# A change to a kernel

A Trainium2 kernel in Tile. Each change is traced through the code before it is run; then its result is given, and at the end why.

## The inputs

From the reference program:

~~~python
D_MODEL = 2048
BATCH = 1
SEQ = 256
DEPTH = 2
GRID_W = 64
CTX_LEN = 256
MIX = D_MODEL
N_MIXERS = 4
BR = MIX // N_MIXERS
S5_GSIZE = 16
S5_GROUPS = BR // S5_GSIZE
S5_STATE = 64
HY_ORDER = 2
HY_EMB = 33
HY_BANDS = (HY_EMB - 1) // 2
HY_FFN = 64
HY_SHORT = 3
HY_FAST_DECAY = 0.3
HY_SLOW_DECAY = 1.5
HY_TARGET = 1e-2
RET_HEADS = 4
RET_DK = BR // RET_HEADS
RET_DV = BR // RET_HEADS
RET_CHUNK = 128
GLA_HEADS = 4
GLA_KW = BR // 2
GLA_DK = GLA_KW // GLA_HEADS
GLA_DV = BR // GLA_HEADS
GLA_LR = 16
GLA_TAU = 16.0
GLA_CHUNK = 64
ROPE_BASE = 10000.0
EPS = 1e-6
SEGMENTS = (
    ('s5_u', BR), ('s5_g', BR),
    ('hy_x', 3 * BR), ('hy_g', BR),
    ('ret_q', RET_HEADS * RET_DK), ('ret_k', RET_HEADS * RET_DK), ('ret_v', BR), ('ret_g', BR),
    ('gla_q', GLA_KW), ('gla_k', GLA_KW), ('gla_v', BR), ('gla_lr', 2 * GLA_LR), ('gla_g', BR),
)
SEG_NAMES = tuple(name for name, _ in SEGMENTS)
IN_W = sum(size for _, size in SEGMENTS)
F32 = jnp.float32
~~~

The reference program's inputs, by name, type and shape:

~~~text
x: float32 [1, 256, 2048]
c: float32 [1, 2048]
ctx: float32 [1, 256, 2048]
c_ctx: float32 [2048]
norm_w: float32 [2, 2048]
ada_w: float32 [2, 2048, 6144]
ada_b: float32 [2, 6144]
w_in: float32 [2, 2048, 6688]
w_out: float32 [2, 2048, 2048]
s5_a_re: float32 [2, 2, 32, 64]
s5_a_im: float32 [2, 2, 32, 64]
s5_log_dt: float32 [2, 2, 32]
s5_b_re: float32 [2, 2, 32, 64, 16]
s5_b_im: float32 [2, 2, 32, 64, 16]
s5_c_re: float32 [2, 2, 32, 16, 64]
s5_c_im: float32 [2, 2, 32, 16, 64]
s5_d: float32 [2, 512]
s5_glu_w: float32 [2, 512, 512]
s5_glu_b: float32 [2, 512]
hy_conv_w: float32 [2, 3, 1536]
hy_conv_b: float32 [2, 1536]
hy_w1: float32 [2, 33, 64]
hy_b1: float32 [2, 64]
hy_f1: float32 [2, 64]
hy_w2: float32 [2, 64, 64]
hy_b2: float32 [2, 64]
hy_f2: float32 [2, 64]
hy_w3: float32 [2, 64, 64]
hy_b3: float32 [2, 64]
hy_f3: float32 [2, 64]
hy_w4: float32 [2, 64, 2048]
hy_bias: float32 [2, 2, 512]
ret_norm_w: float32 [2, 512]
gla_gate_w: float32 [2, 2, 16, 256]
gla_gate_b: float32 [2, 2, 256]
gla_norm_w: float32 [2, 512]
final_norm_w: float32 [2048]
~~~

## The kernel

This version passes the check below. Parts that the changes do not touch are left out, as marked.

~~~python
import math
from contextlib import ExitStack
import numpy as np
import concourse.bass as bass
import concourse.tile as tile
from concourse import mybir
from concourse._compat import with_exitstack
F32 = mybir.dt.float32
F32R = mybir.dt.float32r
I32 = mybir.dt.int32
AF = mybir.ActivationFunctionType
OP = mybir.AluOpType
PSUM = bass.MemoryType.PSUM
DRAM = bass.MemoryType.DRAM
D = 2048
KT = D // 128
IN_W = 6688
LC = 256
T = 512
OFF = {'s5_u': 0, 's5_g': 512, 'hy_x': 1024, 'hy_g': 2560, 'ret_q': 3072, 'ret_k': 3584, 'ret_v': 4096,
       'ret_g': 4608, 'gla_q': 5120, 'gla_k': 5376, 'gla_v': 5632, 'gla_lr': 6144, 'gla_g': 6176}
EPS = 1e-6
MAGIC = 12582912.0
# ... lines 24 to 28 left out
PI = float(np.nextafter(np.float32(math.pi), np.float32(0)))
def constants():
    f8 = np.float64
    c = {}
    c['ident'] = np.eye(128)
    c['ones'] = np.ones((128, 128))
    m = np.arange(256, dtype=f8)
    w = 2 * np.pi * (m + 0.5) / 512
# ... lines 37 to 59 left out
    for h in range(4):
        g = 1.0 - 2.0 ** (-5.0 - h)
        d = s[None, :] - s[:, None]
        ll = g ** np.abs(d) + (d == 0)
        cl = g ** (256 + d) + g ** (256 - d)
        rm[h, 0] = ll.reshape(2, 128, 256).transpose(1, 0, 2)
        rm[h, 1] = cl.reshape(2, 128, 256).transpose(1, 0, 2)
    c['rmask'] = rm * 128 ** -0.5
    inv = 10000.0 ** (-np.arange(32, dtype=f8) / 32)
    pos = np.arange(256)
    al = np.concatenate([(pos // 64)[:, None] * inv, (pos % 64)[:, None] * inv], axis=-1)
    ac = pos[:, None] * (10000.0 ** (-np.arange(64, dtype=f8) / 64))
    ang = np.concatenate([ac, al], 0).T
    c['rope'] = np.stack([np.concatenate([np.cos(ang)] * 2, 0), np.concatenate([-np.sin(ang), np.sin(ang)], 0)], 1)
    sm = np.ones((128, 512))
    sm[:, ::64] = 0
    c['smask'] = sm
    s64 = np.arange(64)
    gm = np.stack([s64[:, None] <= s64[None, :], s64[:, None] >= s64[None, :]], 1)
    c['qidx'] = np.broadcast_to(np.arange(64, dtype=f8), (128, 64))
    md = np.zeros((128, 16))
    for q in range(4):
        md[q * 32:q * 32 + 16] = np.eye(16)
    c['mdiag'] = md
    c = {k: np.ascontiguousarray(v, dtype=np.float32) for k, v in c.items()}
    c['gmask'] = np.ascontiguousarray(np.concatenate([gm, gm], 0).astype(np.int32))
    return c
STAGES = (0, 1, 2, 4, 6, 8)
GRP, GRP0 = 4, 2
MARK = lambda label: None
LAST = ['']
def mark(label):
    LAST[0] = label
    MARK(label)
class Net:
    def __init__(self, ctx, tc, I, C):
        self.tc, self.nc, self.I, self.C = tc, tc.nc, I, C
        nc = tc.nc
        self.kp = ctx.enter_context(tc.tile_pool(name="kp", bufs=1))
        self.sm = ctx.enter_context(tc.tile_pool(name="sm", bufs=2))
        self.tp = ctx.enter_context(tc.tile_pool(name="tp", bufs=2))
        self.ps = ctx.enter_context(tc.tile_pool(name="ps", bufs=4, space=PSUM))
        self.dr = ctx.enter_context(tc.tile_pool(name="dr", bufs=2, space=DRAM))
        self.wp = ctx.enter_context(tc.tile_pool(name="wp", bufs=4))
        self.hp = ctx.enter_context(tc.tile_pool(name="hp", bufs=32))
        kp = self.kp
        self.K = {}
        for k in ('ident', 'ones', 'qidx', 'mdiag', 'gmask'):
            a = C[k]
            t = kp.tile(list(a.shape), I32 if k == 'gmask' else F32, name="c_" + k)
            nc.scalar.dma_start(t, a)
            self.K[k] = t
        self.eps = kp.tile([128, 1], F32, name="eps")
        nc.vector.memset(self.eps, EPS)
        self.hpi = kp.tile([128, 1], F32, name="hpi")
        nc.vector.memset(self.hpi, math.pi / 2)
        self.bg = iter(())
        self.cur = 'A'
    def t2(self):
        return self.tp.tile([128, 512], F32, name="m" + self.cur, tag="m" + self.cur, bufs=NM[self.cur])
    def trt(self):
        return self.tp.tile([128, 512], F32, name="tr", tag="tr", bufs=NTR)
    def hs(self, dt=F32R):
        return self.hp.tile([128, 512], dt, name="hs", tag="hs", bufs=32)
    def const2(self, ap):
        t = self.t2()
        n = 1
        for d in ap.shape[1:]:
            n *= d
        v = t[:ap.shape[0], :n]
        if len(ap.shape) > 2:
            ap = ap.rearrange("p a b -> p (a b)")
        self.nc.scalar.dma_start(v, ap)
        return v
    def pm(self):
        return self.ps.tile([128, 512], F32, name="p" + self.cur, tag="p" + self.cur, bufs=2)
    def pj(self):
        return self.ps.tile([128, 512], F32, name="pj", tag="pj", bufs=3)
    def cp(self, out, in_, eng='s'):
        if eng == 's':
            self.nc.scalar.copy(out, in_)
        elif eng == 'v':
            self.nc.vector.tensor_copy(out, in_)
        else:
            self.nc.gpsimd.tensor_copy(out, in_)
    def tt(self, out, a, b, op, eng='v'):
        (self.nc.vector if eng == 'v' else self.nc.gpsimd).tensor_tensor(out, a, b, op=op)
    def mul(self, out, a, b, eng='v'):
        self.tt(out, a, b, OP.mult, eng)
    def add(self, out, a, b, eng='v'):
        self.tt(out, a, b, OP.add, eng)
    def sub(self, out, a, b, eng='v'):
        self.tt(out, a, b, OP.subtract, eng)
    def stt(self, out, in0, scalar, in1, op0=OP.mult, op1=OP.add):
        self.nc.vector.scalar_tensor_tensor(out, in0, scalar, in1, op0=op0, op1=op1)
    def mm(self, out, lhsT, rhs, start=True, stop=True):
        self.nc.tensor.matmul(out, lhsT, rhs, start=start, stop=stop)
    def tr(self, out, in_):
        p = in_.shape[0]
        self.nc.tensor.transpose(out, in_, self.K['ident'][:p, :p])
    def reduce_2pi(self, r, x, n):
        nc = self.nc
        nc.vector.tensor_scalar(n, x, 1.0 / (2 * math.pi), MAGIC, op0=OP.mult, op1=OP.add)
        nc.vector.tensor_scalar(n, n, MAGIC, None, op0=OP.subtract)
        self.stt(r, n, -C1, x)
        self.stt(r, n, -C2, r)
        self.stt(r, n, -C3, r)
        nc.vector.tensor_scalar(r, r, PI, -PI, op0=OP.min, op1=OP.max)
    def exp_acc(self, out, x, n, r, ni):
        nc = self.nc
        nc.vector.tensor_scalar(out, x, -104.0, 89.0, op0=OP.max, op1=OP.min)
        x = out
        nc.vector.tensor_scalar(n, x, 1.0 / math.log(2.0), MAGIC, op0=OP.mult, op1=OP.add)
        nc.vector.tensor_scalar(n, n, MAGIC, -127.0, op0=OP.subtract, op1=OP.max)
        nc.vector.tensor_scalar(n, n, 128.0, None, op0=OP.min)
        self.stt(r, n, -L1, x)
        self.stt(r, n, -L2, r)
        nc.vector.tensor_scalar(out, r, 1.0 / 5040, None, op0=OP.mult)
        for k in (720, 120, 24, 6, 2, 1):
            self.stt(out, out, 1.0 / k, r, op0=OP.add, op1=OP.mult)
        nc.vector.tensor_scalar(n, n, 127.0, None, op0=OP.add)
        self.cp(ni, n, 'v')
        nc.vector.tensor_scalar(ni, ni, 23, None, op0=OP.logical_shift_left)
        self.stt(out, out, 1.0, ni.bitcast(F32), op0=OP.add, op1=OP.mult)
    def rsqrt_mean(self, r, ss, n, c0=0, g=1):
        r, ss = (x.rearrange("p (g c) -> p g c", g=g)[:, :, c0:] for x in (r, ss))
        self.nc.scalar.activation(r, ss, AF.Sqrt, bias=self.eps[:r.shape[0]], scale=1.0 / n)
        self.nc.vector.reciprocal(r, r)
    VEC = {'norm_w': (0, 16), 'glu_b': (16, 4), 'conv_w': (20, 36), 'conv_b': (56, 12), 'hy_bias': (68, 8),
           'ret_norm': (76, 4), 'gla_norm': (80, 4), 'gate_b': (84, 4)}
    def vectors(self, i):
        nc, I = self.nc, self.I
        rows = self.t2()[:, :128]
        src = {'norm_w': I['norm_w'][i], 'glu_b': I['s5_glu_b'][i], 'conv_w': I['hy_conv_w'][i].rearrange("a b -> (a b)"),
               'conv_b': I['hy_conv_b'][i], 'hy_bias': I['hy_bias'][i].rearrange("a b -> (a b)"),
               'ret_norm': I['ret_norm_w'][i], 'gla_norm': I['gla_norm_w'][i],
               'gate_b': I['gla_gate_b'][i].rearrange("a b -> (a b)")}
        for k, (o, n) in self.VEC.items():
            nc.scalar.dma_start(rows[o:o + n], src[k].rearrange("(n p) -> n p", p=128))
        p = self.pm()
        self.tr(p[:, :88], rows[:88])
        v = self.sm.tile([128, 88], F32, name="vec")
        self.cp(v, p[:, :88])
        return v
    def gla(self, i, v, qd, kd_, vd, lrs, lat_only, y_cb):
        mark(f'gla{i}')
        nc, K = self.nc, self.K
        pl = self.pm()
# ... lines 208 to 211 left out
        gw = self.t2()[:32].rearrange("p (d f) -> p d f", d=2)
        nc.gpsimd.memset(gw, 0.0)
        for d in range(2):
            nc.scalar.dma_start(gw[d * 16:(d + 1) * 16, d, :], self.I['gla_gate_w'][i, d])
        smask = self.const2(self.C['smask'])
        t = self.t2()
        nc.gpsimd.memset(t, 0.0)
        bd = t.rearrange("p (d h t) -> p d h t", d=2, h=2)
        tts = (2, 3) if lat_only else (0, 1, 2, 3)
        lo = 256 if lat_only else 0
        gbo = self.VEC['gate_b'][0]
        for ct in range(2):
# ... lines 224 to 227 left out
            for a in range(2):
                nc.sync.dma_start(vt[a].rearrange("p (t c) -> p t c", t=2),
                                  vd[a * 256:(a + 1) * 256, ct * 256:(ct + 1) * 256].rearrange("(t p) c -> p t c", p=128))
            vv = lambda t, h2: vt[t // 2][:, (t % 2) * 256 + h2 * 128:(t % 2) * 256 + (h2 + 1) * 128]
            QS, KS, QI, SLOT = {}, {}, {}, {}
            for d in range(2):
# ... lines 234 to 243 left out
                if d == 0:
                    nc.vector.tensor_tensor_scan(b, smask, m, initial=0.0, op0=OP.mult, op1=OP.add)
                else:
                    nc.vector.tensor_tensor_scan(b[:, ::-1], smask, m[:, ::-1], initial=0.0, op0=OP.mult, op1=OP.add)
                bv = b.rearrange("p (c t) -> p c t", t=64)
                ref, last = (31, 63) if d == 0 else (32, 0)
# ... lines 250 to 259 left out
                dec = self.sm.tile([128, 8], F32, name="dec")
# ... lines 261 to 271 left out
                S = [self.t2(), self.t2()]
# ... lines 273 to 291 left out
            ss = self.sm.tile([128, 8], F32, name="gss")
            o = {}
            for t in tts:
# ... lines 295 to 301 left out
                for h2 in range(2):
                    for d in range(2):
                        for c2 in range(2):
                            cs = slice(c2 * 64, (c2 + 1) * 64)
                            nc.vector.copy_predicated(bd[cs, d, h2, cs], K['gmask'][cs, d, :], pav[h2][cs, d, :])
                at = self.t2()
                atv = at[:, :256].rearrange("p (h t) -> p h t", h=2)
# ... lines 309 to 311 left out
                for h2 in range(2):
                    po = self.pm()
                    hs = slice(h2 * 64, (h2 + 1) * 64)
                    hc = slice(0, 128)
                    todo = [(c2, 2 * t + c2, d) for c2 in range(2) for d in range(2) if 2 * t + c2 in SLOT[d]]
                    self.mm(po[:, hc], atv[:, h2, :], vv(t, h2), start=True, stop=not todo)
                    for n, (c2, c, d) in enumerate(todo):
                        self.mm(po[c2 * 64:(c2 + 1) * 64, hc], QI[d][hs, c * 64:(c + 1) * 64], SLOT[d][c][hs],
                                start=False, stop=n == len(todo) - 1 or todo[n + 1][0] != c2)
                    o[t, h2] = oo[:, (t % 2) * 256 + h2 * 128:(t % 2) * 256 + (h2 + 1) * 128]
                    self.norm_part(po[:, hc], o[t, h2], ss[:, h2 * 4 + t:h2 * 4 + t + 1])
# ... lines 323 to 325 left out
    def norm_part(self, po, o, ss):
        j = self.sm.tile([128, 128], F32, name="junk")
        self.nc.scalar.activation(j, po, AF.Square, accum_out=ss)
        self.cp(o, po)
    def norm_out(self, o, r, lo, h, y_cb):
        p = self.pm()
        for n, x in enumerate(o):
            self.nc.vector.tensor_scalar(x, x, r[:, n:n + 1], None, op0=OP.mult)
            self.tr(p[:, lo + n * 128:lo + (n + 1) * 128], x)
        y_cb(h, p)
    def ret(self, qd, kd, vd, lat_only, y_cb):
        mark(f'ret{int(lat_only)}')
        nc = self.nc
        cosT, sinT = self.t2(), self.t2()
# ... lines 340 to 343 left out
        for h in range(4):
# ... lines 345 to 369 left out
            ss = self.sm.tile([128, 4], F32, name="rss")
# ... lines 371 to 389 left out
    def hy_filters(self, i):
        nc, I, K = self.nc, self.I, self.K
        mark(f'hyf{i}')
        sv = self.sm.tile([128, 6], F32, name="hyv", bufs=1)
# ... lines 394 to 418 left out
        nc, I, K = self.nc, self.I, self.K
# ... lines 420 to 471 left out
    def hy_conv(self, v, ct, p, lat_only):
        nc = self.nc
        wo, bo = self.VEC['conv_w'][0], self.VEC['conv_b'][0]
        w = [v[:, wo + j * 12 + ct:wo + j * 12 + ct + 1] for j in range(3)]
        x = self.trt()
        n = 256 if lat_only else 512
        nc.scalar.activation(x[:, :n], p[:, :n], AF.Identity, bias=v[:, bo + ct:bo + ct + 1], scale=w[1])
        xs, pv = (a[:, :n].rearrange("p (s t) -> p s t", t=256) for a in (x, p))
        self.stt(xs[:, :, 1:], pv[:, :, :-1], w[0], xs[:, :, 1:])
        self.stt(xs[:, :, :-1], pv[:, :, 1:], w[2], xs[:, :, :-1])
        return x
    def hyena(self, i, v, kfd, xd, lat_only, y_cb):
# ... lines 484 to 494 left out
        for o in range(2):
            for s in range(ns):
# ... lines 497 to 510 left out
                Y = {}
# ... lines 512 to 553 left out
    def cmul(self, orr, oi, ar, ai, br, bi, t1, t2, eng=('v', 'v')):
        e0, e1 = eng
        self.mul(orr, ar, br, e0)
        self.mul(t1, ai, bi, e0)
        self.sub(orr, orr, t1, e0)
        self.mul(oi, ar, bi, e1)
        self.mul(t2, ai, br, e1)
        self.add(oi, oi, t2, e1)
    def s5_params(self, i):
        mark(f's5par{i}')
        nc, I, K = self.nc, self.I, self.K
        P = {}
# ... lines 566 to 569 left out
        ld = self.sm.tile([32, 2], F32, name="s5ld", bufs=1)
# ... lines 571 to 576 left out
        sa, sb, sc = (self.t2().rearrange("p (k g) -> p k g", g=32) for _ in range(3))
        a_re, a_im, dt, lam, mag, th, r, n, sn, cs, den, t1, co_re, co_im, nr, t8 = (sa[:, k] for k in range(16))
        prm = self.sm.tile([128, 2, 32], F32, name="s5prm", bufs=1)
# ... lines 580 to 618 left out
        py, px = (self.t2().rearrange("p (r g t) -> p r g t", r=2, t=8) for _ in range(2))
        lo, hi = slice(0, 64), slice(64, 128)
        for ri, w in ((0, pr), (1, pi)):
            up = lambda h, s: w[h, s].rearrange("p t g -> p g t")
            self.cp(py[lo, ri], up(lo, slice(0, 8)), 'v')
            self.cp(py[hi, ri], up(hi, slice(7, None, -1)), 'v')
# ... lines 625 to 632 left out
        cbr = self.sm.tile([128, 33, 16], F32, name="cbr", bufs=1)
        cbi = self.sm.tile([128, 33, 16], F32, name="cbi", bufs=1)
        nc.vector.memset(cbr[:, 32], 0.0)
        nc.vector.memset(cbi[:, 32], 0.0)
        bc = lambda x: x[:, :, None].to_broadcast([128, 32, 16])
        g3 = lambda x: x.rearrange("p (g i) -> p g i", i=16)
        t3, t4 = self.t2(), self.t2()
        self.cmul(cbr[:, :32], cbi[:, :32], g3(braw[0]), g3(braw[1]), bc(co_re), bc(co_im), g3(t3), g3(t4))
        P['cb'] = (cbr, cbi)
        dq = self.sm.tile([128, 8], F32, name="s5d", bufs=1)
# ... lines 643 to 649 left out
        for k in ('s5_c_re', 's5_c_im'):
# ... lines 651 to 659 left out
            self.cp(y, p)
            P['c'].append(y.rearrange("p (g o) -> p g o", o=16))
        return P
    def s5_gen(self, i, P, hb):
        mark(f's5gen{i}')
        nc, K = self.nc, self.K
        g0 = hb * 4
        gs = slice(g0, g0 + 4)
        v4 = lambda x: x.rearrange("p (g o t) -> p g o t", g=4, o=16)
        bo = lambda x: x[:, gs, :, None].to_broadcast([128, 4, 16, 8])
        bt = lambda x: x[:, gs, None, :].to_broadcast([128, 4, 16, 8])
        ta, tb = self.t2(), self.t2()
        wr, wi, xr, xi = (self.t2() for _ in range(4))
# ... lines 673 to 702 left out
        self.add(kcv[:, 7], kcv[:, 7], pv[0][:, 0])
        self.stt(kcv[:, 7], K['mdiag'], P['dq'][:, hb:hb + 1], kcv[:, 7])
        kd = self.dr.tile([128, 240], F32, name="kd")
        nc.sync.dma_start(kd, kc[:, :240])
        M = self.t2()
        for q in range(4):
            src = bass.AP(tensor=kd.tensor, offset=kd.offset + q * 32 * 240, ap=[[240, 16], [16, 8], [1, 128]])
            nc.sync.dma_start(M[:, q * 128:(q + 1) * 128], src)
        Ws = []
        for x in (xr, xi):
# ... lines 713 to 716 left out
            self.cp(w, p)
            Ws.append(w)
        t1, snp, rho = (self.t2() for _ in range(3))
        ang, cs = t1[:, :256], t1[:, 256:]
        sn = snp[:, :256]
        v = lambda x: x.rearrange("p (g q) -> p g q", q=64)
        self.mul(v(ang), K['qidx'][:, None, :].to_broadcast([128, 4, 64]), P['ph'][:, gs, None].to_broadcast([128, 4, 64]), 'g')
        self.reduce_2pi(ang, ang, snp[:, 256:])
        nc.scalar.activation(sn, ang, AF.Sin)
        nc.scalar.activation(ang, ang, AF.Abs)
        nc.scalar.activation(cs, ang, AF.Sin, scale=-1.0, bias=self.hpi)
        nc.gpsimd.tensor_scalar(snp[:, 256:], sn, -1.0, 0.0, op0=OP.mult, op1=OP.add)
        rv = rho.rearrange("p (r g q) -> p r g q", r=2, q=64)
        for r in range(2):
            self.cp(rv[:, r], P['rho'][:, gs, None].to_broadcast([128, 4, 64]), 'g')
        nc.gpsimd.memset(rho.rearrange("p (a q) -> p a q", q=64)[:, :, 0:1], 0.0)
        return dict(M=M, Ws=Ws, Wy=Wy, snp=snp, cs=cs, rho=rho)
    def s5_run(self, u, G, lat_only, y):
        mark(f's5run{int(lat_only)}')
        nc = self.nc
        p = self.pm()
        for q in range(4):
            uq = u[:, q * 64:(q + 1) * 64]
            ur = uq.rearrange("p (s c) -> p s c", s=2)[:, :, ::-1]
            for ri in range(2):
# ... lines 742 to 744 left out
                self.mm(o[64:].rearrange("p (s c) -> p s c", s=2), w[:, 64:], ur)
        r2 = lambda x: x.rearrange("p (r f) -> p r f", r=2)
        csb = G['cs'][:, None, :].to_broadcast([128, 2, 256])
        snb = r2(G['snp'])
# ... lines 749 to 753 left out
        c = self.t2()
        nc.vector.tensor_tensor_scan(c, G['rho'], a, initial=0.0, op0=OP.mult, op1=OP.add)
        self.mul(r2(a), r2(c), csb)
        self.mul(r2(b), r2(c)[:, ::-1], snb, 'g')
        g = self.t2()
        gv, av, bv = (x.rearrange("p (a q) -> p a q", q=64) for x in (g, a, b))
        lo, hi = slice(0, 64), slice(64, 128)
        nc.gpsimd.memset(gv[lo, :, 0:1], 0.0)
        self.sub(gv[lo, :, 1:64], av[lo, :, 0:63], bv[lo, :, 0:63])
        if not lat_only:
            nc.gpsimd.memset(gv[hi, :, 31:32], 0.0)
            self.sub(gv[hi, :, 30::-1], av[hi, :, 0:31], bv[hi, :, 0:31])
        self.sub(gv[hi, :, 63:31:-1], av[hi, :, 31:63], bv[hi, :, 31:63])
        py = self.pm()
# ... lines 768 to 783 left out
    def s5_store_u(self, ud):
        def f(ct, p):
            x = self.trt()
            self.cp(x.rearrange("p (t q) -> p t q", t=8)[:, ::-1], p.rearrange("p (q t) -> p t q", t=8))
            self.nc.sync.dma_start(ud[ct * 8:(ct + 1) * 8].rearrange("g (i t) q -> (g i) (t q)", t=8), x)
        return f
    def s5_mix(self, i, P, v, ud, lat_only, y_cb):
        nc, I = self.nc, self.I
        nq = 32 if lat_only else 64
        yd = self.dr.tile([32, 128, nq], F32, name=f"yd{i}", bufs=1)
        for b in range(4):
            U = self.t2()
            nc.sync.dma_start(U.rearrange("p (g q) -> p g q", g=8), ud[b * 8:(b + 1) * 8].rearrange("g p q -> p g q"))
            y = self.t2()
            for h in range(2):
                G = self.s5_gen(i, P, 2 * b + h)
                self.s5_run(U[:, h * 256:(h + 1) * 256], G, lat_only, y[:, h * 4 * nq:(h + 1) * 4 * nq])
            nc.sync.dma_start(yd[b * 8:(b + 1) * 8].rearrange("g p q -> p g q"), y[:, :8 * nq].rearrange("p (g q) -> p g q", g=8))
        mark(f's5glu{i}')
        g = []
        n = 8 * nq
        gb = self.VEC['glu_b'][0]
        for ct in range(4):
            y = self.t2()
            nc.sync.dma_start(y[:, :n], yd[ct * 8:(ct + 1) * 8].rearrange("g (o t) q -> (g o) (t q)", t=8))
            nc.scalar.activation(y[:, :n], y[:, :n], AF.Gelu_apprx_tanh)
            g.append(y)
        w = []
        for k in range(4):
            x = self.t2()
            nc.sync.dma_start(x, I['s5_glu_w'][i, k * 128:(k + 1) * 128])
            w.append(x)
        for ct in range(4):
            p = self.pm()
# ... lines 818 to 821 left out
            o = self.t2()
            tq = lambda x: x[:, :n].rearrange("p (t q) -> p t q", t=8)
            self.mul(o[:, :n].rearrange("p (q t) -> p t q", t=8), tq(g[ct]), tq(s))
            y_cb(ct, o)
    def s5_test(self, i, v, u_src, lat_only, wo):
        ud = self.dr.tile([32, 128, 64], F32, name="ud")
        for ct in range(4):
            x = u_src(ct)
            p = self.pm()
            self.nc.vector.tensor_copy(p, x)
            self.s5_store_u(ud)(ct, p)
        def cb(ct, o):
            p = self.pm()
            lo = 256 if lat_only else 0
            self.cp(p[:, lo:], o[:, :512 - lo])
            wo(ct, p)
        P = self.s5_params(i)
        self.s5_mix(i, P, v, ud, lat_only, cb)
    def split(self, hi, lo, x):
        self.nc.scalar.copy(hi, x)
        self.nc.vector.tensor_tensor(lo, x, hi.bitcast(F32), op=OP.subtract)
    def raw(self):
        return self.wp.tile([128, 2, 272], F32, name="raw", tag="raw", bufs=NRAW)
    def whl(self, tag):
        return self.wp.tile([128, 2, 272], F32R, name=tag, tag=tag, bufs=NHL)
    def wpart(self, src, r0, c0, w, step=True):
        raw = self.raw()[:, :, :w]
        self.nc.sync.dma_start(raw, src[r0:r0 + 256, c0:c0 + w].rearrange("(k p) c -> p k c", p=128))
        hi, lo = self.whl('whi')[:, :, :w], self.whl('wlo')[:, :, :w]
        self.split(hi, lo, raw)
        if step:
            self.step()
        return hi, lo
    def step(self, n=1):
        lab = LAST[0]
        for _ in range(n):
            next(self.bg, None)
        mark(lab)
    def proj_part(self, W, kq, c0, ps, t0, first, last, step=True):
        hi, lo = self.wpart(W, kq * 256, c0, 256, step)
        for j in range(2):
            cs = slice(j * 128, (j + 1) * 128)
            o = ps[j][:, t0:]
            for k in range(2):
                xh, xl = self.hh[kq * 2 + k][:, t0:], self.hl[kq * 2 + k][:, t0:]
                self.mm(o, hi[:, k, cs], xh, start=first and k == 0, stop=False)
                self.mm(o, hi[:, k, cs], xl, start=False, stop=False)
                self.mm(o, lo[:, k, cs], xh, start=False, stop=last and k == 1)
    def proj_t(self, W, c0, ncol, t0, cb):
        mark(f'pt{int(t0 > 0)}@{c0}')
        for a in range(0, ncol, 256):
            ps = [self.pj(), self.pj()]
            for kq in range(8):
                self.proj_part(W, kq, c0 + a, ps, t0, kq == 0, kq == 7)
            for j in range(2):
                cb(a // 128 + j, ps[j])
    def proj_n(self, W, c0, w, toks, cb, banks=None, order=range(8), step=True):
        mark(f'pn{len(toks)}@{c0}')
        per = 512 // w
        banks = [b() for b in banks or [self.pj] * (-(-len(toks) // per))]
        for nq, kq in enumerate(order):
            hi, lo = self.wpart(W, kq * 256, c0, w, step)
            for n, t in enumerate(toks):
                tk = slice(t * 128, (t + 1) * 128)
                o = banks[n // per][:, n % per * w:(n % per + 1) * w]
                for k in range(2):
                    kk = kq * 2 + k
                    mm = lambda a, b, start, stop: self.nc.tensor.matmul(o, a, b, start=start, stop=stop, skip_group_check=per > 1)
                    mm(self.hh[kk][:, tk], hi[:, k], nq == 0 and k == 0 and n % per == 0, False)
                    mm(self.hh[kk][:, tk], lo[:, k], False, False)
                    mm(self.hl[kk][:, tk], hi[:, k], False, nq == 7 and k == 1)
        for n, t in enumerate(toks):
            cb(t, banks[n // per][:, n % per * w:(n % per + 1) * w])
    def silu_c(self):
        nc = self.nc
        sc = self.kp.tile([128, KT, 32], F32, name="sc")
        nc.vector.memset(sc, 0.0)
        c2 = self.kp.tile([128, 2, KT], F32, name="c2")
        nc.sync.dma_start(c2[:, 0], self.I['c'].rearrange("b (p k) -> p (b k)", k=KT))
        nc.sync.dma_start(c2[:, 1], self.I['c_ctx'].rearrange("(p k) -> p k", k=KT))
        nc.scalar.activation(sc[:, :, 0:2], c2.rearrange("p v k -> p k v"), AF.Silu)
        self.sc = sc
    def ada(self, i, cols, n, group, done):
        nc = self.nc
        w = n // 2
        p = self.ps.tile([128, 512], F32, name="pa", tag="pa", bufs=1)[:, :w]
        src = self.I['ada_w'][i].rearrange("(p k) c -> p k c", k=KT)
        wl = min(n, 512)
        nk = 512 // wl
        loads = [(k, s, a) for k in range(0, KT, nk) for s in range(2) for a in range(0, n, wl)]
        todo = []
        for m, (k, s, a) in enumerate(loads):
            mark(f'ada{i}')
            x = self.raw().rearrange("p a b -> p (a b)")[:, :512].rearrange("p (k c) -> p k c", k=nk)
            nc.sync.dma_start(x, src[:, k:k + nk, cols[s] + a:cols[s] + a + wl])
            for dk in range(nk):
                for b in range(0, wl, w):
                    todo.append((2 * s + (a + b) // w, k + dk, x[:, dk, b:b + w]))
            if (m + 1) % group == 0:
                for j, kk, xx in todo:
                    self.mm(p[j * 32:(j + 1) * 32], self.sc[:, kk], xx, start=kk == 0, stop=kk == KT - 1)
                todo = []
            if m < len(loads) - 1:
                yield
        r = self.sm.tile([128, 512], F32, name="adr", bufs=1)[:, :w]
        self.cp(r, p)
        done(r)
        yield
    def ada_cols(self, r, adab, k0, m):
        n = r.shape[1] // 128
        p = self.ps.tile([128, 512], F32, name="pa", tag="pa", bufs=1)
        for s in range(n):
            self.tr(p[:, s * 128:(s + 1) * 128], r[:, s * 128:(s + 1) * 128])
        pv = p[:, :n * 128].rearrange("p (s j w) -> p j s w", s=n, w=32)
        for sec in range(2):
            b = adab[:, sec * 16 + k0:sec * 16 + k0 + 2 * n].rearrange("p (j s) -> p j s", s=n)[:, :, :, None].to_broadcast([128, 2, n, 2])
            mv = m[:, sec, k0:k0 + 2 * n].rearrange("p (j s) v -> p j s v", s=n)
            self.add(mv, pv[:, 2 * sec:2 * sec + 2, :, 0:2], b)
    def ada_feat(self, i, f0, n, m, adab, group=GRP):
        return self.ada(i, (f0, 2048 + f0), n, group, lambda r: self.ada_cols(r, adab, f0 // 128, m))
    def ada_gate(self, i):
        def done(r):
            self.nc.sync.dma_start(self.gd[i], r)
        return self.ada(i, (4096, 5120), 1024, GRP, done)
    def gate_row(self, i, v, j):
        nc = self.nc
        x, b = self.t2(), self.t2()
        nc.sync.dma_start(x, self.gd[i][j * 32 + v].partition_broadcast(128))
        nc.sync.dma_start(b, self.I['ada_b'][i, 4096 + j * 512:4096 + (j + 1) * 512].partition_broadcast(128))
        self.add(x, x, b, 'g')
        return x
    def adab_cols(self, i):
        rows = self.t2()[:48, :128]
        self.nc.scalar.dma_start(rows, self.I['ada_b'][i].rearrange("(n p) -> n p", p=128))
        p = self.pm()
        self.tr(p[:, :48], rows)
        b = self.sm.tile([128, 48], F32, name="adab")
        self.cp(b, p[:, :48], 'v')
        return b
    def sumsq(self, ss, n, x):
        j = self.trt()[:, :x.shape[1]]
        self.nc.scalar.activation(j, x, AF.Square, accum_out=ss[:, n:n + 1])
    def rstd(self, ss):
        nt = ss.shape[1]
        s = self.sm.tile([128, 4], F32, name="xs1")[:, :nt]
        self.nc.vector.reduce_sum(s, ss, axis=mybir.AxisListType.X)
        r = self.sm.tile([128, 4], F32, name="xrs")[:, :nt]
        self.rsqrt_mean(r, s, D)
        return r
    def rrow(self, rs):
        p = self.pm()
        for t in range(4):
            d = self.sm.tile([128, 128], F32, name="junk")
            self.nc.vector.tensor_scalar(d, self.K['ident'], rs[:, t:t + 1], None, op0=OP.mult)
            self.mm(p[:, t * 128:(t + 1) * 128], self.K['ones'], d)
        x = self.t2()
        self.cp(x, p)
        return x
    def warm_sqrt(self, ss):
        j = self.sm.tile([128, 1], F32, name="warm")
        self.nc.scalar.activation(j, ss[:, 0, 0:1], AF.Sqrt, bias=self.eps, scale=1.0 / D)
    def make_h(self, k, x, m, vec, rrow):
        mark('makeh')
        nc = self.nc
        a = self.sm.tile([128, 2], F32, name="acol", bufs=4)
        self.stt(a, m[:, 1, k], 1.0, vec[:, k:k + 1].to_broadcast([128, 2]), op0=OP.add, op1=OP.mult)
        f = self.trt()
        halves = ((1, slice(0, 256)), (0, slice(256, 512)))
        for v, ts in halves:
            self.stt(f[:, ts], x[:, ts], a[:, v:v + 1], rrow[:, ts], op0=OP.mult, op1=OP.mult)
        hi, lo = self.hs(), self.hs()
        for v, ts in halves:
            b = m[:, 0, k, v:v + 1]
            nc.scalar.activation(hi[:, ts], f[:, ts], AF.Identity, bias=b)
            self.stt(lo[:, ts], f[:, ts], b, hi[:, ts].bitcast(F32), op0=OP.add, op1=OP.subtract)
        self.hh.append(hi)
        self.hl.append(lo)
    def y_put(self, lat):
        lo = 256 if lat else 0
        self.ys = self.dr.tile([16, 128, 512], F32, name="ys")
        def put(k, x):
            self.nc.sync.dma_start(self.ys[k, :, :512 - lo], x[:, :512 - lo])
        def y_from_psum(base):
            def f(h, p):
                x = self.t2()
                self.cp(x[:, lo:], p[:, lo:])
                put(base + h, x[:, lo:])
            return f
        return put, y_from_psum
    def spill(self, dst, t0, scale=None):
        def f(j, p):
            x = self.trt()
            if scale:
                self.nc.scalar.mul(x[:, t0:], p[:, t0:], scale)
            else:
                self.cp(x[:, t0:], p[:, t0:])
            self.nc.sync.dma_start(dst[j * 128:(j + 1) * 128, t0:], x[:, t0:])
        return f
    def spill_n(self, dst, c0, w):
        def f(t, p):
            x = self.trt()
            self.cp(x[:, :w], p[:, :w])
            self.nc.sync.dma_start(dst[t * 128:(t + 1) * 128, c0:c0 + w], x[:, :w])
        return f
    def dram(self, name, a, b):
        return self.dr.tile([a, b], F32, name=name)
    def qk_units(self, lat):
        lo = 256 if lat else 0
        self.ud, self.gq, self.gk = self.dr.tile([32, 128, 64], F32, name="ud"), self.dram("gq", 256, 512), self.dram("gk", 256, 512)
        self.rq, self.rk = self.dram("rq", 512, 512), self.dram("rk", 512, 512)
        return [('s5_u', 512, 0, self.s5_store_u(self.ud)), ('gla_q', 256, lo, self.spill(self.gq, lo, 0.125)),
                ('gla_k', 256, 0, self.spill(self.gk, 0)), ('ret_q', 512, lo, self.spill(self.rq, lo)),
                ('ret_k', 512, 0, self.spill(self.rk, 0))]
    def layer0_qk(self, xT, m, adab, vec, rrow, between):
        W = self.I['w_in'][0]
        units = [(OFF[n] + a, a // 128, cb) for n, w, _, cb in self.qk_units(False) for a in range(0, w, 256)]
        part = {}
        bounds = STAGES
        stage = lambda f: self.ada_feat(0, bounds[f] * 256, (bounds[f + 1] - bounds[f]) * 256, m, adab, 1 if f == 0 else GRP0)
        for _ in stage(0):
            pass
        last = len(bounds) - 2
        for f in range(last + 1):
            kqs = range(bounds[f], bounds[f + 1])
# ... lines 1046 to 1048 left out
            if f < last:
                self.bg = stage(f + 1)
                steps = (bounds[f + 2] - bounds[f + 1]) * 16 // (len(units) * len(kqs))
            between(f)
            for n, (c0, j0, cb) in enumerate(units):
                bank = self.pj if n % 2 == 0 else self.pm
                self.cur = 'B'
                ps = [bank(), bank()]
                mark(f'qk{f}')
                for kq in kqs:
                    self.proj_part(W, kq, c0, ps, 0, kq == kqs[0], kq == kqs[-1], False)
                    self.step(steps)
                for j in range(2):
                    if f == 0:
                        part[n, j] = self.t2()
                        self.cp(part[n, j], ps[j])
                    else:
                        self.add(part[n, j], part[n, j], ps[j])
                    if f == last:
                        cb(j0 + j, part[n, j])
            for _ in self.bg:
                pass
    def layer(self, i, vec, P, kfd, before_gates):
        nc, I = self.nc, self.I
        lat = i == 1
        W = I['w_in'][i]
# ... lines 1075 to 1078 left out
        if lat:
            units = self.qk_units(lat)
            proj = lambda k: self.proj_t(W, OFF[units[k][0]], *units[k][1:])
            proj(0)
        self.cur = 'A'
# ... lines 1084 to 1089 left out
        def ev(t, p):
            x = self.trt()
            self.cp(x[:, :240], p[:, :240])
            nc.sync.dma_start(vd[t * 128:(t + 1) * 128, 272:], x[:, :240])
            x = self.sm.tile([128, 32], F32, name="lrn", bufs=4)
            self.cp(x, p[:, 240:272], 'v')
            lrs[t] = x
# ... lines 1097 to 1110 left out
        def hx(j, p):
            x = self.hy_conv(vec, j, p[:, lo:], lat)
            nc.sync.dma_start(xd[j * 128:(j + 1) * 128, :n], x[:, :n])
        self.proj_t(W, OFF['hy_x'], 1536, lo, hx)
        self.cur = 'B'
        self.hyena(i, vec, kfd, xd, lat, lambda ct, o: put(4 + ct, o))
        self.cur = 'A'
        before_gates()
        y = {}
        def gate(base, nv):
            def f(j, p):
                s = self.trt()
                nc.scalar.activation(s[:, :n], p[:, lo:], AF.Silu)
                o = y[base + j] = self.t2()
                o = o[:, :n]
                nc.sync.dma_start(o, self.ys[base + j, :, :n])
                if nv is None:
                    self.mul(o, o, s[:, :n])
                else:
                    c = self.VEC[nv][0] + j
                    self.stt(o, o, vec[:, c:c + 1], s[:, :n], op1=OP.mult)
            return f
        self.proj_t(W, OFF['s5_g'], 512, lo, gate(0, None))
        self.proj_t(W, OFF['gla_g'], 512, lo, gate(12, 'gla_norm'))
        self.proj_t(W, OFF['ret_g'], 512, lo, gate(8, 'ret_norm'))
        self.proj_t(W, OFF['hy_g'], 512, lo, gate(4, None))
        mark(f'ysplit{i}')
        self.hh, self.hl = [None] * 16, [None] * 16
        for k in (0, 1, 2, 3, 12, 13, 14, 15, 8, 9, 10, 11, 4, 5, 6, 7):
            hi, l_ = self.hs(), self.hs()
            self.split(hi[:, :n], l_[:, :n], y[k][:, :n])
            self.hh[k], self.hl[k] = hi, l_
    WKQ = (0, 1, 6, 7, 4, 5, 2, 3)
    def w_out(self, i, c, toks, t0, x, gt, ss, step=True):
        cs = slice(c % 2 * 256, (c % 2 + 1) * 256)
        mark(f'wout{i}')
        def res(t, p):
            xx = x(t, c // 2)[:, cs]
            j = self.trt()[:, :256]
            self.mul(j, p[:, :256], gt[1 if t + t0 < 2 else 0][:, cs])
            self.add(xx, xx, j, 'v' if c == 7 else 'g')
            self.sumsq(ss[:, t], c, xx)
        self.proj_n(self.I['w_out'][i], c * 256, 256, toks, res, order=self.WKQ, step=step)
    def run(self, out):
        nc, I, tc = self.nc, self.I, self.tc
        self.gd = [self.dr.tile([128, 512], F32, name=f"gd{i}", bufs=1) for i in range(2)]
        kfd = [self.dr.tile([2, 2, 2, 128, 512], F32, name=f"kfd{i}", bufs=1) for i in range(2)]
        x1d = self.dr.tile([256, 2048], F32, name="x1d", bufs=1)
        src = lambda t: I['ctx'][0, t * 128:(t + 1) * 128] if t < 2 else I['x'][0, (t - 2) * 128:(t - 1) * 128]
        self.silu_c()
        self.cur = 'B'
        rows = []
        for t in range(4):
            r = [self.t2() for _ in range(4)]
            for c in range(4):
                nc.sync.dma_start(r[c], src(t)[:, c * 512:(c + 1) * 512])
            rows.append(r)
        self.cur = 'A'
        vec = [self.vectors(0), self.vectors(1)]
        adab = [self.adab_cols(0), self.adab_cols(1)]
        m = [self.sm.tile([128, 2, 16, 2], F32, name=f"mod{i}", bufs=1) for i in range(2)]
        hk = self.hy_kf(0, kfd[0])
        ss = self.sm.tile([128, 4, 8], F32, name="xss")
        for t in range(4):
            for c in range(4):
                self.sumsq(ss[:, t], c, rows[t][c])
        rrow = self.rrow(self.rstd(ss[:, :, :4]))
        self.cur = 'B'
        xT = []
        for k in range(KT):
            p = self.pm()
            for t in range(4):
                self.tr(p[:, t * 128:(t + 1) * 128], rows[t][k // 4][:, (k % 4) * 128:(k % 4 + 1) * 128])
            x = self.hs(F32)
            self.cp(x, p, 's' if k % 2 else 'v')
            xT.append(x)
        self.hh, self.hl = [], []
        Ps = {}
        def between(f):
            self.cur = 'A'
            if f == 1:
                for _ in hk:
                    pass
            if f == 1:
                Ps[0] = self.s5_params(0)
        self.layer0_qk(xT, m[0], adab[0], vec[0], rrow, between)
        def background():
            yield from self.ada_gate(0)
            for q in range(4):
                yield from self.ada_feat(1, q * 512, 512, m[1], adab[1])
            yield from self.ada_gate(1)
        self.bg = background()
        nxt = {}
        self.layer(0, vec[0], Ps[0], kfd[0], lambda: nxt.update({v: self.gate_row(0, v, 0) for v in (1, 0)}))
        x1, xT = {}, []
        def x0(t, c):
            if (t, c) not in x1:
                cur, self.cur = self.cur, 'B'
                x1[t, c] = self.t2()
                self.cur = cur
                nc.sync.dma_start(x1[t, c], src(t)[:, c * 512:(c + 1) * 512])
            return x1[t, c]
        ss = self.sm.tile([128, 4, 8], F32, name="xss")
        for c in range(8):
            self.cur = 'A'
            if c % 2 == 0:
                gt, nxt = nxt, {v: self.gate_row(0, v, c // 2 + 1) for v in (1, 0)} if c < 6 else None
            if c == 6:
                self.warm_sqrt(ss)
            self.w_out(0, c, range(4), 0, x0, gt, ss, c < 6)
            if c % 2:
                for t in (2, 3):
                    nc.sync.dma_start(x1d[(t - 2) * 128:(t - 1) * 128, c // 2 * 512:(c // 2 + 1) * 512], x1[t, c // 2])
            self.cur = 'B'
            for k in (2 * c, 2 * c + 1):
# ... lines 1226 to 1229 left out
                self.cp(x, p, 's' if k % 2 else 'v')
                xT.append(x)
            self.cur = 'A'
            if c == 0:
# ... lines 1234 to 1239 left out
        self.hh, self.hl = [], []
        for k in range(KT):
            self.make_h(k, xT[k], m[1], vec[1], rrow)
        nxt = {}
        self.layer(1, vec[1], Ps[1], kfd[1], lambda: nxt.update({0: self.gate_row(1, 0, 0)}))
        x2 = {}
        def xl(t, c):
            if (t, c) not in x2:
                cur, self.cur = self.cur, 'B'
                x2[t, c] = self.t2()
                self.cur = cur
                nc.sync.dma_start(x2[t, c], x1d[t * 128:(t + 1) * 128, c * 512:(c + 1) * 512])
            return x2[t, c]
        ss = self.sm.tile([128, 2, 8], F32, name="xs2")
        for c in range(8):
            if c == 6:
                self.warm_sqrt(ss)
            if c % 2 == 0:
                gt, nxt = nxt, {0: self.gate_row(1, 0, c // 2 + 1)} if c < 6 else None
                fw = self.t2()
                nc.scalar.dma_start(fw, I['final_norm_w'][c // 2 * 512:(c // 2 + 1) * 512].partition_broadcast(128))
            self.w_out(1, c, range(2), 2, xl, gt, ss)
            cs = slice(c % 2 * 256, (c % 2 + 1) * 256)
            for t in range(2):
                xx = x2[t, c // 2][:, cs]
                self.mul(xx, xx, fw[:, cs], 'v' if c == 7 else 'g')
        mark('final')
        rs = self.rstd(ss)
        for t in range(2):
            for c in range(4):
                x, r = x2[t, c], rs[:, t:t + 1]
                if c == 2:
                    nc.scalar.mul(x, x, r)
                else:
                    nc.vector.tensor_scalar(x, x, r, None, op0=OP.mult)
                (nc.sync if c % 2 else nc.scalar).dma_start(out[0, t * 128:(t + 1) * 128, c * 512:(c + 1) * 512], x)
@with_exitstack
def tile_kernel(ctx: ExitStack, tc: tile.TileContext, I, C, out):
    N = Net(ctx, tc, I, C)
    N.run(out)
NM = {'A': 16, 'B': 20}
NTR, NRAW, NHL = 5, 9, 6
def kernel(**inputs):
    import concourse.bacc as _bacc
    from concourse.bass_utils import run_bass_kernel_spmd as _run
    nc = _bacc.Bacc("TRN2", target_bir_lowering=False, num_devices=1)
    arrays, I, C = {}, {}, {}
    for pre, src, dst in (("in_", inputs, I), ("const_", constants(), C)):
        for name, a in src.items():
            a = np.ascontiguousarray(a)
            arrays[f"{pre}{name}_dram"] = a
            dst[name] = nc.dram_tensor(f"{pre}{name}_dram", a.shape, mybir.dt.from_np(a.dtype), kind="ExternalInput").ap()
    out = nc.dram_tensor("out_0_dram", (1, 256, D), F32, kind="ExternalOutput").ap()
    with tile.TileContext(nc, schedule_with_timeline_sim=True) as tc:
        tile_kernel(tc, I, C, out)
    r = _run(nc, [arrays], core_ids=[0])
    return r.results[0]["out_0_dram"]
~~~

## The check

Each version is built for the chip and then run in the instruction-level simulator with its race detector on. The run must end, and the outputs must be finite and agree with the reference within bounds. A version can fail by a data race, a semaphore race, a deadlock, NaN or inf, wrong values, a read of memory that it has not written, or a refusal by the build. The simulator fills memory that was never written with NaN and refuses most reads of bytes that still belong to an earlier tile. Tile gives a tile its slot at its first write; tiles of one tag take their slots in the order in which the code first writes them, while other ready work may be reordered; a deadlock over slots is found when the kernel is built.

## Change 1, to the kernel above

~~~diff
--- before.py
+++ after.py
@@ -81,6 +81,7 @@
     for q in range(4):
         md[q * 32:q * 32 + 16] = np.eye(16)
     c['mdiag'] = md
+    c['ones1'] = np.broadcast_to(np.eye(2, 32), (128, 2, 32))
     c = {k: np.ascontiguousarray(v, dtype=np.float32) for k, v in c.items()}
     c['gmask'] = np.ascontiguousarray(np.concatenate([gm, gm], 0).astype(np.int32))
     return c
@@ -101,10 +102,11 @@
         self.ps = ctx.enter_context(tc.tile_pool(name="ps", bufs=4, space=PSUM))
         self.dr = ctx.enter_context(tc.tile_pool(name="dr", bufs=2, space=DRAM))
         self.wp = ctx.enter_context(tc.tile_pool(name="wp", bufs=4))
+        self.acp = ctx.enter_context(tc.tile_pool(name="acp", bufs=4))
         self.hp = ctx.enter_context(tc.tile_pool(name="hp", bufs=32))
         kp = self.kp
         self.K = {}
-        for k in ('ident', 'ones', 'qidx', 'mdiag', 'gmask'):
+        for k in ('ident', 'ones', 'qidx', 'mdiag', 'gmask', 'ones1'):
             a = C[k]
             t = kp.tile(list(a.shape), I32 if k == 'gmask' else F32, name="c_" + k)
             nc.scalar.dma_start(t, a)
@@ -939,14 +941,57 @@
             self.add(mv, pv[:, 2 * sec:2 * sec + 2, :, 0:2], b)
     def ada_feat(self, i, f0, n, m, adab, group=GRP):
         return self.ada(i, (f0, 2048 + f0), n, group, lambda r: self.ada_cols(r, adab, f0 // 128, m))
+    def ada_el(self, i, cols, nv, done):
+        nc = self.nc
+        src = self.I['ada_w'][i].rearrange("(p k) c -> p k c", k=KT)
+        acc = {(s, v): self.acp.tile([128, 512], F32, name="acc", tag="acc", bufs=4) for s in range(2) for v in range(nv)}
+        todo = []
+        def take():
+            s, k, x = todo.pop(0)
+            mark(f'ada{i}')
+            for v in range(nv):
+                e = ELENG[v]
+                a, c = acc[s, v], self.sc[:, k, v:v + 1]
+                if k == 0:
+                    e(nc).tensor_scalar(a, x, c, 0.0, op0=OP.mult, op1=OP.add)
+                else:
+                    e(nc).scalar_tensor_tensor(a, x, c, a, op0=OP.mult, op1=OP.add)
+        for s in range(2):
+            for k in range(KT):
+                mark(f'ada{i}')
+                x = self.raw().rearrange("p a b -> p (a b)")[:, :512]
+                nc.sync.dma_start(x, src[:, k, cols[s]:cols[s] + 512])
+                todo.append((s, k, x))
+                if len(todo) > ELAG:
+                    take()
+                yield
+        while todo:
+            take()
+        p = self.ps.tile([128, 512], F32, name="pa", tag="pa", bufs=1)[:, :256]
+        for v in range(nv):
+            for s in range(2):
+                for a in range(2):
+                    j = 2 * s + a
+                    self.mm(p[j * 32:(j + 1) * 32], self.K['ones1'][:, v], acc[s, v][:, a * 256:(a + 1) * 256],
+                            start=v == 0, stop=v == nv - 1)
+        r = self.sm.tile([128, 512], F32, name="adr", bufs=1)[:, :256]
+        self.cp(r, p)
+        done(r)
+        yield
+    def ada_feat_el(self, i, f0, m, adab):
+        return self.ada_el(i, (f0, 2048 + f0), 2, lambda r: self.ada_cols(r, adab, f0 // 128, m))
     def ada_gate(self, i):
-        def done(r):
-            self.nc.sync.dma_start(self.gd[i], r)
-        return self.ada(i, (4096, 5120), 1024, GRP, done)
+        def done(a):
+            def f(r):
+                self.nc.sync.dma_start(self.gd[i][:, a], r)
+            return f
+        for a in range(2):
+            yield from self.ada_el(i, (4096 + a * 1024, 4608 + a * 1024), 2 - i, done(a))
     def gate_row(self, i, v, j):
         nc = self.nc
         x, b = self.t2(), self.t2()
-        nc.sync.dma_start(x, self.gd[i][j * 32 + v].partition_broadcast(128))
+        for b_ in range(2):
+            nc.sync.dma_start(x[:, b_ * 256:(b_ + 1) * 256], self.gd[i][(2 * (j % 2) + b_) * 32 + v, j // 2].partition_broadcast(128))
         nc.sync.dma_start(b, self.I['ada_b'][i, 4096 + j * 512:4096 + (j + 1) * 512].partition_broadcast(128))
         self.add(x, x, b, 'g')
         return x
@@ -1153,7 +1198,7 @@
         self.proj_n(self.I['w_out'][i], c * 256, 256, toks, res, order=self.WKQ, step=step)
     def run(self, out):
         nc, I, tc = self.nc, self.I, self.tc
-        self.gd = [self.dr.tile([128, 512], F32, name=f"gd{i}", bufs=1) for i in range(2)]
+        self.gd = [self.dr.tile([128, 2, 256], F32, name=f"gd{i}", bufs=1) for i in range(2)]
         kfd = [self.dr.tile([2, 2, 2, 128, 512], F32, name=f"kfd{i}", bufs=1) for i in range(2)]
         x1d = self.dr.tile([256, 2048], F32, name="x1d", bufs=1)
         src = lambda t: I['ctx'][0, t * 128:(t + 1) * 128] if t < 2 else I['x'][0, (t - 2) * 128:(t - 1) * 128]
@@ -1197,7 +1242,7 @@
         def background():
             yield from self.ada_gate(0)
             for q in range(4):
-                yield from self.ada_feat(1, q * 512, 512, m[1], adab[1])
+                yield from self.ada_feat_el(1, q * 512, m[1], adab[1])
             yield from self.ada_gate(1)
         self.bg = background()
         nxt = {}
@@ -1278,7 +1323,9 @@
     N = Net(ctx, tc, I, C)
     N.run(out)
 NM = {'A': 16, 'B': 20}
-NTR, NRAW, NHL = 5, 9, 6
+NTR, NRAW, NHL = 5, 7, 5
+ELENG = (lambda nc: nc.gpsimd, lambda nc: nc.gpsimd)
+ELAG = 2
 def kernel(**inputs):
     import concourse.bacc as _bacc
     from concourse.bass_utils import run_bass_kernel_spmd as _run
~~~

### Trace

1. The hunks, in order.
   - `constants` gains `ones1`, [128, 2, 32].
   - `Net.__init__` gains the SBUF pool `acp` (4 bufs) and loads `ones1` into `kp`.
   - `ada_el` and `ada_feat_el` are new. They use tag `acc`, tag `raw`, PSUM tag `pa`, `adr` and the Pool engine.
   - `ada_gate` becomes two `ada_el` passes that write `gd[i][:, a]`. `gate_row` reads two 256-column pieces.
   - `gd` becomes [128, 2, 256].
   - `background` uses `ada_feat_el` for layer 1's features.
   - `NRAW` goes from 9 to 7 and `NHL` from 6 to 5. `ELENG` is Pool for both vectors, and `ELAG = 2`.

2. `ones1`: `np.eye(2, 32)` broadcast over 128 partitions gives `ones1[p, v, m] = (m == v)`. As `lhsT`, `K['ones1'][:, v]` is [128, 32], and the product puts the partition sum of `acc` in output row v and zeros in the other 31 rows. For nv=2, v=0 has `start=True` and v=1 accumulates into the same rows. Row 0 then holds vector 0 and row 1 vector 1, the layout that `ada_cols` reads with `0:2`. Each j has its own 32-partition quadrant, and the Trainium skill states that the start flag clears bits per bank and per quadrant written, so j=1's start does not clear j=0's bits. This matches the old layout.

3. SBUF: `acp` adds 4*2048 = 8192 bytes per partition and `ones1` adds 256. Removed are 2 raw slots of 2*272*4 = 2176 bytes and one slot each of `whi` and `wlo`, 4*2176 = 8704 in all. Net is -256 bytes, so space does not grow.

4. Are the Pool operands legal? `e(nc).tensor_scalar(a, x, c, 0.0, ...)` and `scalar_tensor_tensor(a, x, c, a, ...)` read `x` (raw, SBUF), `c` ([128,1] of `sc`, SBUF, fp32) and `a` (SBUF). None is in PSUM, which Pool cannot touch. The Trainium skill does not say whether Pool takes this three-operand form; nothing printed shows a refusal. Each lane reads only its own partition, written earlier by the same core, and Tile supplies the semaphores. First write at `k == 0` covers all 512 columns.

5. Slots of `raw`: at k=0 and k=1 `todo` has 1 then 2 entries and nothing is taken. At k=2 it has 3 and load 0 is taken. At the last load two remain, taken on the next call. Each `wpart` takes one raw, splits it, then steps, so between a load and its consumer lie two more ada raws and at most a few weight raws, under 7. The consumer is traced before the slot's next owner, so no cycle forms. During `layer0_qk` the old `ada` runs with groups of at most `GRP0` = 2 loads, also within 7. For `acc`, the order of creation (0,0),(0,1),(1,0),(1,1) is the order of first writes, and the next pass waits on matmuls already traced. `whi`/`wlo` with 5 are consumed at once by the matmuls that follow.

6. `gd` indexing: pass a, section s covers columns 4096 + a*1024 + s*512, so j = 2a + s. `gate_row` reads partition `(2 * (j % 2) + b_) * 32 + v` and block `j // 2`. For j=3, b_=1, v=0: partition 96, block 1, which holds s=1, a=1, upper half. Correct. With i=1, nv=1, only v=0 is read. Correct.

7. The generators changed length, and nothing but `step()` visibly advances `self.bg`. Does everything finish before its reader?
   Old `ada`, gate: n=1024, `wl`=512, `nk`=1, 16*2*2 = 64 loads; 63 yields in the loop plus the last one, 64 calls. Old feature: n=512, 32 loads, 32 calls. Old total up to the end of the layer 1 features: 64 + 4*32 = 192.
   New `ada_el`: `yield` follows every one of the 32 loads, then the drain, matmuls, `done(r)` and one more `yield`: 33 calls, with `done` in the 33rd. The gate is 2*33 = 66 and the features are 4*33 = 132, so 198.

8. Steps available after `self.bg = background()`, until `make_h` of layer 1. In `layer(0, ...)` the remaining columns are 6688 - 2048 = 4640. `hy_x` is 1536/256*8 = 48 steps and the four gates are 4*2*8 = 64. `ret_v`, `gla_v` and `gla_lr` are 1056 columns; the calls are in left-out lines, but `ev` shows a 272-wide piece (240 + 32) starting at `vd` column 272, so 272, 272, 256, 256, hence 4*8 = 32 if each is one pass over all tokens. That gives 144. `self.w_out(0, c, range(4), 0, x0, gt, ss, c < 6)` steps only for c=0..5, 48 more. Total 192.
   That equals the old demand of 192 exactly, which also fits the `c < 6`.

9. First reader: `before_gates` of layer 0 calls `gate_row(0, v, 0)` after 32 + 48 = 80 steps. `gd[0]` is complete at call 66. This closes.

10. Second reader: `self.make_h(k, xT[k], m[1], vec[1], rrow)` for k = 0..15, with no step between `w_out` c=5 and it in the printed lines. After 192 calls, 66 + 3*33 = 165 finish gate 0 and q=0..2, and q=3 has had 27 of 33. Its `done`, which calls `ada_cols(r, adab, 12, m)` and writes `m[1][:, :, 12:16]`, has not been traced. At k=12 `make_h` reads `m[:, 1, k]` and `m[:, 0, k, v:v + 1]`, which nothing earlier in the program writes. `m[1]` is `bufs=1`, and its columns 0..11 were written, so the tile has its slot.
    Could a left-out line drain the generator? Lines 1234 to 1239 hold the body of `if c == 0:` and must yield layer 1's `rrow`; they are unseen. A drain there would also run gate 1 at once and leave the steps of layer 1 idle, which does not sit with the exact 192.

11. What follows: Tile orders the later write of columns 12..15 after the reads, since dependencies follow program order. The bytes were never written, so they are NaN. `a` reads them, `f`, `hi` and `lo` of k=12..15 depend on `a`, and every layer 1 projection contracts over them. It happens on every schedule. Gate 1 ends in layer 1, where its 66 calls plus the 6 left over fit: the q/k units alone give 64 and more follow before `before_gates`.

12. Ranking: the layout, space, slots and indices close. The count of calls fails: 198 needed, 192 given, so `m[1]` columns 12..15 are read before they are written. The form of Pool's `scalar_tensor_tensor` and the left-out lines of `run` and `layer` are the remaining doubts. Forecast: the run meets NaN from these modulation columns in layer 1's `make_h`; a report worded as an unwritten read is the nearest alternative.

Verdict before the run: it produces NaN or inf (chance of passing: 17 in 100).

### Result

The version was refused by the build.

~~~text
ValueError: I-4106: Engine Pool is invalid for TensorScalarPtr instruction. Must be DVE. A scalar_tensor_tensor runs only on the Vector engine (DVE), and the compiler refuses the program. Use nc.vector.scalar_tensor_tensor
  line 1243, in background: yield from self.ada_gate(0)
  line 989, in ada_gate: yield from self.ada_el(i, (4096 + a * 1024, 4608 + a * 1024), 2 - i, done(a))
  line 966, in ada_el: take()
  line 958, in take: e(nc).scalar_tensor_tensor(a, x, c, a, op0=OP.mult, op1=OP.add)
~~~

## Trying a fix

The build refuses line 958 in `take`: `scalar_tensor_tensor` runs only on the Vector engine, and both entries of `ELENG` name Pool. The chain 1243, 989, 966 is gate 0's first pass. With `ELAG = 2`, load 0 is taken at k=2 through `tensor_scalar`; load 1, taken at k=3, is the first to reach `scalar_tensor_tensor`. Step 4 left this legality open. The `ELENG` line set it off; naming Vector there keeps the fused accumulation for both vectors without a scratch tile. A repair must also supply the calls that steps 7 to 10 find missing: `ada_el` yields 33 times against 32 before, so 198 calls meet 192 likely steps. Omitting the yield after the last load puts the drain and `done(r)` in call 32.

~~~diff
--- before.py
+++ after.py
@@ -965,5 +965,6 @@
                 if len(todo) > ELAG:
                     take()
-                yield
+                if s * KT + k < 2 * KT - 1:
+                    yield
         while todo:
             take()
@@ -1325,5 +1326,5 @@
 NM = {'A': 16, 'B': 20}
 NTR, NRAW, NHL = 5, 7, 5
-ELENG = (lambda nc: nc.gpsimd, lambda nc: nc.gpsimd)
+ELENG = (lambda nc: nc.vector, lambda nc: nc.vector)
 ELAG = 2
 def kernel(**inputs):
~~~

Vector already runs this form in `stt`, in place too, and every operand is in SBUF. Gate 0 now takes 64 calls and the features 128, so `m[1]` is complete at call 192, before `make_h`, and no `raw` tile stays pending while `w_out` runs c=6 and c=7. Space is unchanged. The remaining risks are slot order with 7 `raw` and 5 split tiles, the tight SBUF total, and left-out lines that affect the step count. Chance of passing: 82 in 100.

The patched version passed the check.

The pass confirms that the program builds and runs in the simulator with both hunks; it was not run on a chip. The patch cures the fault for the check and gives up running the multiply-adds on Pool, beside the Vector engine's work. The yield hunk was not tested alone, so it is not proven needed; the 192 steps rest partly on left-out lines. Draining `self.bg` before `make_h` would be another place, not tried here.

## Why change 1 failed

The deciding rule comes from the build's message: this fused operation has no Pool form, wherever its operands lie. Before the change the printed code kept to it through the helper `stt`, which is fixed to `nc.vector` and takes no engine argument. The operand checks of the trace could not reveal a rule about the instruction itself.

On a chip. The build refuses this version, so no program exists and nothing reaches a chip.

The trace in hindsight. Step 4 went wrong. It quoted the very instruction, checked memories and partitions, and then moved on with "nothing printed shows a refusal", which weighed the lack of a rule almost as legality. The printed code gave a hint: `tt`, beside `stt`, can choose `self.nc.gpsimd`, and every printed Pool compute call before the change is a plain copy, `tensor_tensor`, `tensor_scalar` or memset. Step 12 still listed the form as a doubt, but the forecast of NaN was wrong: the hint should have ranked a refusal first, since the build comes before the simulator.

The shortfall that steps 7 to 10 count is likely a second fault of the version, with part of the count inferred from left-out lines. No run shows it: the refusal came first, and the patched version yields as often per feature pass as the kernel before the change did. The NaN of step 11 was never reached.

Three smaller claims of the trace are also false, and none of them decided the result. In step 4, "written earlier by the same core" fits only `a`: a DMA writes `x`, and the Scalar engine writes the columns of `sc` that `c` reads. Step 5's bound of "at most a few weight raws, under 7" clashes with the count of step 10: after call 192 two loads of q=3 would still wait for their consumers while `w_out` takes 16 `raw` tiles for c=6 and c=7 without a step. Step 7's "nothing but `step()` visibly advances `self.bg`" overlooks `for _ in self.bg:` in `layer0_qk`; that loop ends before `self.bg = background()`, so it does not change the count.

To carry over. When a change moves an instruction to another engine, check that the engine takes that instruction, not only its operands; here `scalar_tensor_tensor` is accepted on the Vector engine alone, and a helper that offers no engine choice is a sign worth following.
